# A change to a kernel

A Trainium2 kernel in Tile. Each change is traced through the code before it is run; then its result is given, and at the end why.

## The inputs

From the reference program:

~~~python
D_MODEL = 2048
BATCH = 1
SEQ = 256
DEPTH = 1
MEM_LEN = 256
ATT_HEADS = 8
HEAD_DIM = 128
ATT_WIDTH = ATT_HEADS * HEAD_DIM
IDX_HEADS = 16
IDX_DIM = 64
TOPK_MAX = 256
Q_BLOCK = 128
POOL_WINDOWS = (2, 4, 8, 16)
N_POOL = len(POOL_WINDOWS)
POOL_GROUP = 128
POOL_WIDTH = N_POOL * POOL_GROUP
MEM_HEADS = 4
MEM_WIDTH = MEM_HEADS * HEAD_DIM
N_BRANCH = 3
D_FF = 5632
ALPHA = (2 * DEPTH) ** 0.25
BETA = (8 * DEPTH) ** -0.25
LN_EPS = 1e-5
SPLIT_SIZES = (ATT_WIDTH, ATT_WIDTH, ATT_WIDTH, IDX_HEADS * IDX_DIM, IDX_DIM, IDX_HEADS, POOL_WIDTH, MEM_WIDTH, N_BRANCH * D_MODEL)
SPLIT_IDX = tuple(int(v) for v in np.cumsum(SPLIT_SIZES)[:-1])
D_IN = int(sum(SPLIT_SIZES))
kernel_name = "hybrid_dsa_pool_mem_macaron_deepnorm"
f32 = jnp.float32
_drawn_inputs = setup_inputs
def setup_inputs(seed: int = 0) -> dict:
    key = jax.random.key(seed)
    ks = jax.random.split(key, 21)
    L, D = DEPTH, D_MODEL
    def n(k, shape, scale):
        return jax.random.normal(k, shape, jnp.float32) * scale
    return {
        "x": n(ks[0], (BATCH, SEQ, D), 1.0),
        "mem": n(ks[1], (BATCH, MEM_LEN, D), 1.0),
        "w_ffn1_up": n(ks[2], (L, D, 2 * D_FF), D ** -0.5),
        "w_ffn1_down": n(ks[3], (L, D_FF, D), BETA * D_FF ** -0.5),
        "ln1_g": 1.0 + n(ks[4], (L, D), 0.02),
        "ln1_b": n(ks[5], (L, D), 0.02),
        "w_in": n(ks[6], (L, D, D_IN), D ** -0.5),
        "b_gate": n(ks[7], (L, N_BRANCH * D), 0.1),
        "w_mem_kv": n(ks[8], (L, D, 2 * MEM_WIDTH), D ** -0.5),
        "w_pool": n(ks[9], (L, N_POOL, POOL_GROUP, POOL_GROUP), POOL_GROUP ** -0.5),
        "pool_scale": 1.0 + n(ks[10], (L, POOL_WIDTH), 0.02),
        "w_br_att": n(ks[11], (L, ATT_WIDTH, D), ATT_WIDTH ** -0.5),
        "w_br_pool": n(ks[12], (L, POOL_WIDTH, D), POOL_WIDTH ** -0.5),
        "w_br_mem": n(ks[13], (L, MEM_WIDTH, D), MEM_WIDTH ** -0.5),
        "w_out": n(ks[14], (L, D, D), BETA * D ** -0.5),
        "ln2_g": 1.0 + n(ks[15], (L, D), 0.02),
        "ln2_b": n(ks[16], (L, D), 0.02),
        "w_ffn2_up": n(ks[17], (L, D, 2 * D_FF), D ** -0.5),
        "w_ffn2_down": n(ks[18], (L, D_FF, D), BETA * D_FF ** -0.5),
        "ln3_g": 1.0 + n(ks[19], (L, D), 0.02),
        "ln3_b": n(ks[20], (L, D), 0.02),
    }
def setup_inputs(seed=0):
    import zlib
    import numpy as np
    out = dict(_drawn_inputs(seed))
    spreads = {}
    factors = {'b_gate': 5.65,
     'pool_scale': 166.624,
     'ln2_g': 2.717,
     'ln2_b': 2.872,
     'ln3_g': 24.785,
     'ln3_b': 24.433,
     'mem': 4.005,
     'ln1_b': 3.775,
     'w_mem_kv': 3.942,
     'w_br_mem': 3.864,
     'w_br_att': 6.968}
    for name, (base, spread) in spreads.items():
        noise = np.random.default_rng([zlib.crc32(name.encode()), seed]).standard_normal(out[name].shape)
        drawn = base * np.exp(spread * noise) if base else spread * noise
        out[name] = __import__('jax').numpy.asarray(drawn.astype(out[name].dtype))
    for name, factor in factors.items():
        out[name] = (out[name] * factor).astype(out[name].dtype)
    return out
~~~

## The kernel

This version passes the check below.

~~~python
from contextlib import ExitStack, nullcontext
import numpy as np
import concourse.bass as bass
import concourse.tile as tile
from concourse import mybir
from concourse._compat import with_exitstack
F32 = mybir.dt.float32
F32R = mybir.dt.float32r
AF = mybir.ActivationFunctionType
ALU = mybir.AluOpType
AX = mybir.AxisListType
PSUM = bass.MemoryType.PSUM
DRAM = bass.MemoryType.DRAM
P = 128
SEQ = 256
D_MODEL = 2048
D_FF = 5632
KD = D_MODEL // P
KF = D_FF // P
NFF = D_FF // 512
ND = D_MODEL // 512
ATT_HEADS = 8
IDX_HEADS = 16
MEM_HEADS = 4
TOPK = 64
WINDOWS = (2, 4, 8, 16)
ALPHA = 2.0 ** 0.25
EPS = 1e-5
SCALE = P ** -0.5
BIG = 1e38
TAKEN = -3e38
W_CHUNKS = dict(q=(0, 1), k=(2, 3), v=(4, 5), qi=(6, 7), u=(8,), qm=(9,))
GL0 = 10
PAGES = dict(pg=22, gt=6)
TMPS = 8
HIDDEN = ((0, 4), (4, 8), (8, NFF))
class Layer:
    def __init__(self, ctx, tc):
        self.tc, self.nc = tc, tc.nc
        pool = lambda name, **kw: ctx.enter_context(tc.tile_pool(name=name, bufs=1, **kw))
        self.sb = pool("sb")
        self.ps = pool("ps", space=PSUM)
        self.dram = pool("dram", space=DRAM)
        self.n = 0
        self.waiting = []
        self.back = []
        self.mark = None
    def after_mark(self):
        return self.behind(self.mark)
    def behind(self, ins):
        return nullcontext() if ins is None else self.tc.issue_after(ins.ins)
    def hold(self, page):
        self.mark = self.nc.gpsimd.tensor_copy(self.tile("held", [P, 1], F32, 2), page.bitcast(F32)[:, :1])
    def later(self, stages):
        self.waiting.append(stages)
    def tick(self):
        while self.waiting:
            if next(self.waiting[0], self) is not self:
                return True
            self.waiting.pop(0)
        return False
    def drain(self):
        while self.tick():
            pass
    def tile(self, tag, shape, dt=F32, bufs=1):
        self.n += 1
        return self.sb.tile(shape, dt, name=f"{tag}_{self.n}", tag=tag, bufs=bufs)
    def page(self, dt=F32, tag="pg"):
        return self.tile(tag, [P, 1024], dt, PAGES[tag])
    def pages(self, n, dt=F32R, tags=()):
        return [self.page(dt, tags[i] if i < len(tags) else "pg") for i in range(n)]
    def tmp(self, shape=(P, 512), dt=F32):
        return self.tile("tmp", list(shape), dt, TMPS)
    def acc(self):
        self.n += 1
        return self.ps.tile([P, 512], F32, name=f"acc_{self.n}", tag="ps", bufs=8)
    def tr(self):
        self.n += 1
        return self.ps.tile([P, 512], F32, name=f"tr_{self.n}", tag="ps", bufs=8)
    def split(self, h, l, src):
        self.nc.scalar.copy(h, src)
        self.nc.vector.tensor_sub(l, src, h.bitcast(F32))
    def split_scaled(self, h, l, src, scale):
        self.nc.scalar.activation(h, src, AF.Copy, scale=scale)
        self.nc.vector.scalar_tensor_tensor(l, src, scale, h.bitcast(F32), op0=ALU.mult, op1=ALU.subtract)
    def raw(self, shape=(P, 2, 512)):
        return self.tile("raw", list(shape), F32, 9)
    def load_half(self, src, i):
        raw = self.raw()
        self.nc.sync.dma_start(raw, src[:, 2 * i:2 * i + 2, :])
        return raw
    def halves(self, raw, paged=False):
        if paged:
            h, l = (self.page(F32R).rearrange("p (k n) -> p k n", k=2) for _ in range(2))
        else:
            h = self.tile("wh", [P, 2, 512], F32R, 4)
            l = self.tile("wl", [P, 2, 512], F32R, 4)
        self.split(h, l, raw)
        return h, l
    def load_w(self, src, paged=False, cut=None):
        out = []
        for i in range(2):
            if cut is None:
                out.append(self.halves(self.load_half(src, i), paged))
                continue
            raw = self.raw()
            h = self.tile("wh", [P, 2, 512], F32R, 4)
            l = self.tile("wl", [P, 2, 512], F32R, 4)
            for k in range(2):
                cut(2 * i + k)
                self.nc.sync.dma_start(raw[:, k, :], src[:, 2 * i + k, :])
                self.split(h[:, k, :], l[:, k, :], raw[:, k, :])
            out.append((h, l))
        return out
    def gemm(self, act, w, groups, head=0, tail=0, before=None, cut=None, between=None):
        nc = self.nc
        accs = [self.acc(), self.acc()]
        kts = 4 * groups
        self.products = []
        def step(tt, kt, wh, wl):
            ah, al = act(kt, tt)
            for i, (a, b) in enumerate(((ah, wh), (ah, wl), (al, wh))):
                self.products.append(nc.tensor.matmul(accs[tt], lhsT=a, rhs=b, start=kt == 0 and i == 0,
                                                      stop=kt == kts - 1 and i == 2))
        held = []
        for g in range(groups):
            if before is not None:
                before(g)
            ws = self.load_w(w[g], paged=g < head - 2 or groups - tail <= g < groups - 2,
                             cut=cut if g == 0 else None)
            parts = [(4 * g + kk, ws[kk // 2][0][:, kk % 2, :], ws[kk // 2][1][:, kk % 2, :]) for kk in range(4)]
            held += parts
            if g < head - 1 or groups > g + 1 > groups - tail:
                continue
            if g == head - 1 or g >= groups - tail:
                order = [(tt, part) for tt in range(2) for part in held]
            else:
                order = [(tt, part) for part in held for tt in range(2)]
            for i, (tt, part) in enumerate(order):
                if between is not None and g == head - 1 and i == len(held):
                    between()
                step(tt, *part)
            held = []
            self.tick()
        return accs
    def forms(self, hp, lp):
        nc = self.nc
        a = self.page()
        nc.vector.tensor_add(a, hp.bitcast(F32), lp.bitcast(F32))
        q = a.rearrange("p (j k i t) -> p i j k t", j=2, k=2, i=2)
        f = self.page()
        fv = f.rearrange("p (f k t) -> p f k t", f=4, k=2)
        nc.vector.tensor_sub(fv[:, 0], q[:, 1, 0], q[:, 1, 1])
        nc.vector.tensor_sub(fv[:, 1], fv[:, 0], q[:, 0, 0])
        nc.vector.tensor_sub(fv[:, 2], q[:, 0, 0], q[:, 1, 0])
        nc.vector.tensor_add(fv[:, 3], q[:, 0, 1], fv[:, 1])
        h, l = self.page(F32R), self.page(F32R)
        self.split(h, l, f)
        return h, l
    def pair(self, act, forms, w0, w1, groups, take, done):
        nc = self.nc
        banks, left = {}, {}
        others = range(1, groups)
        def add(bank, lhs, w, close=None):
            fresh = bank not in banks
            if fresh:
                banks[bank] = self.acc()
                left[bank] = {"00": 1, "01": 1, "10": 4, "11": 1}[bank] + 2 * len(others)
            left[bank] -= 1
            for k in range(2):
                ah, al = lhs(k)
                for i, (a, b) in enumerate(((ah, w[0]), (ah, w[1]), (al, w[0]))):
                    nc.tensor.matmul(banks[bank], lhsT=a, rhs=b[:, k, :], start=fresh and k == 0 and i == 0,
                                     stop=(close is not None or left[bank] == 0) and k == 1 and i == 2,
                                     skip_group_check=bank in ("10", "11"))
            if close is not None:
                take(close, banks[bank])
            if left[bank] == 0:
                take(bank, banks[bank])
        def quarter(g, i, j):
            return lambda k: act(4 * g + 2 * j + k, i)
        def form(i):
            return lambda k: tuple(v[:, (2 * i + k) * P:(2 * i + k + 1) * P] for v in forms)
        def whole(g, col, j):
            w = self.halves(self.load_half((w0, w1)[col][g], j))
            for i in range(2):
                add(f"{i}{col}", quarter(g, i, j), w)
        raw = {}
        def one():
            raw["00"] = self.load_half(w0[0], 0)
            raw["01"] = self.load_half(w1[0], 0)
            s = self.halves(raw["00"])
            nc.vector.tensor_add(raw["00"], raw["00"], raw["01"])
            add("10", quarter(0, 0, 0), s, "1")
        def two():
            raw["10"] = self.load_half(w0[0], 1)
            s = self.halves(raw["10"])
            add("00", quarter(0, 0, 1), s)
        def five():
            raw["11"] = self.load_half(w1[0], 1)
            s = self.halves(raw["00"])
            nc.vector.tensor_add(raw["00"], raw["00"], raw["11"])
            add("11", form(0), s, "5")
        def six():
            s = self.halves(raw["00"])
            nc.vector.tensor_add(raw["00"], raw["00"], raw["10"])
            nc.vector.tensor_add(raw["01"], raw["01"], raw["11"])
            add("10", form(1), s, "16")
        def seven():
            s = self.halves(raw["01"])
            add("10", form(2), s, "167")
        def three():
            s = self.halves(raw["11"])
            add("01", form(3), s)
        def four():
            s = self.halves(raw["00"])
            add("10", quarter(0, 1, 1), s)
        units = [[lambda g=g, j=j, col=col: whole(g, col, j) for g in others for j in range(2)] for col in range(2)]
        return ([one, two, five, six, seven], [units[1][0], three, units[1][1], four] + units[1][2:],
                units[0] + [done])
    def stream(self, parts):
        front, middle, back = parts
        behind = self.back
        for i in range(max(len(front), len(behind))):
            for step in behind[i:i + 1] + front[i:i + 1]:
                step()
        self.back = back
        for i, step in enumerate(middle):
            step()
            if i > 1:
                self.tick()
    def flush(self):
        for step in self.back:
            step()
        self.back = []
    def act_pages(self, hp, lp):
        def act(kt, tt):
            s = slice((kt % 4) * 256 + tt * P, (kt % 4) * 256 + tt * P + P)
            return hp[kt // 4][:, s], lp[kt // 4][:, s]
        return act
    def transpose4(self, src):
        t = self.tr()
        for i in range(4):
            self.nc.tensor.transpose(t[:, i * P:(i + 1) * P], src[:, i * P:(i + 1) * P], self.ident)
        return t
    @staticmethod
    def part(page, tt):
        return page.rearrange("p (k t) -> p k t", k=4)[:, :, tt * P:(tt + 1) * P]
    def to_feature(self, src, hpage, lpage, tt, scale=None):
        t = self.transpose4(src).rearrange("p (k t) -> p k t", k=4)
        h, l = self.part(hpage, tt), self.part(lpage, tt)
        if scale is None:
            self.split(h, l, t)
        else:
            self.split_scaled(h, l, t, scale)
    def load_split_T(self, src, hp, lp, i, queue, page=None):
        raw = self.raw((P, 1024)) if page is None else page
        queue.dma_start(raw, src[:, 4 * i:4 * i + 4, :].rearrange("p k t -> p (k t)"))
        self.split(hp[i], lp[i], raw)
    def ffn(self, xh, xl, w_up, w_down, resid, g, b, finish, before_last=None, before=None, cut=None,
            filler=None, between=None):
        nc = self.nc
        act = self.act_pages(xh, xl)
        norm = Norm(self, resid, g, b)
        forms = None
        def place(ts, ph, pl):
            for tt in range(2):
                self.to_feature(ts[tt], ph, pl, tt)
                yield
        def up(j, hh, hl):
            s = {}
            def take(name, bank):
                if name in ("1", "5", "16", "167"):
                    s[name] = self.tmp()
                    nc.scalar.copy(s[name], bank)
                if name == "16":
                    nc.vector.tensor_sub(s["16"], s["5"], s["16"])
                elif name == "01":
                    nc.vector.tensor_add(s["16"], bank, s["16"])
                elif name == "11":
                    nc.vector.tensor_sub(s["167"], bank, s["167"])
                elif name == "00":
                    nc.vector.tensor_add(s["1"], bank, s["1"])
                elif name == "10":
                    s["10"] = bank
            def done():
                gated((s["1"], s["10"]), (s["16"], s["167"]), hh, hl)
            return self.pair(act, forms, w_up[j], w_up[NFF + j], 4, take, done)
        def gated(a, u, hh, hl):
            ph, pl = self.page(F32R), self.page(F32R)
            ts = [self.tmp(), self.tmp()]
            for tt, t in enumerate(ts):
                nc.scalar.activation(t, a[tt], AF.Tanh, scale=0.5)
                nc.vector.scalar_tensor_tensor(t, t, 1.0, a[tt], op0=ALU.add, op1=ALU.mult)
                nc.vector.scalar_tensor_tensor(t, t, 0.25, u[tt], op0=ALU.mult, op1=ALU.mult)
            self.later(place(ts, ph, pl))
            hh.append(ph)
            hl.append(pl)
        for lo, hi in HIDDEN:
            hh, hl = [], []
            for j in range(lo, hi):
                if j == 0:
                    a = self.gemm(act, w_up[0], 4, head=4 if before is None else 0, before=before, cut=cut,
                                  between=between)
                    u = self.gemm(act, w_up[NFF], 4)
                    forms = self.forms(xh[0], xl[0])
                    gated(a, u, hh, hl)
                else:
                    self.stream(up(j, hh, hl))
            last = hi == NFF
            if lo == 0:
                self.hold(hh[1])
                norm.load()
            if last:
                self.hold(hh[0])
                norm.load_scales()
            w = [w_down[n][lo:hi] for n in range(ND)]
            norm.add(self.act_pages(hh, hl), w, hi - lo, lo == 0, last, before_last,
                     3 if before_last is None else 2, self.forms(hh[0], hl[0]))
        norm.finish(finish, filler)
    def project_norm(self, act, w, groups, resid, g, b, finish):
        norm = Norm(self, resid, g, b)
        norm.load()
        norm.load_scales()
        norm.add(act, w, groups, True, True, None, 4)
        return norm.finish(finish, defer=True)
    def norm_to_feature(self, dram):
        def finish():
            hp = self.pages(ND)
            lp = self.pages(ND)
            self.out_pages = (hp, lp)
            def sink(tt, n, zz):
                self.to_feature(zz, hp[n], lp[n], tt)
                self.nc.gpsimd.dma_start(dram[tt * P:(tt + 1) * P, 512 * n:512 * n + 512], zz)
            return sink
        return finish
    def softmax(self, s, src, m):
        nc = self.nc
        st = self.tile("sm", [P, 4], F32, 4)
        nc.vector.tensor_reduce(st[:, 0:1], src, axis=AX.X, op=ALU.max, negate=True)
        nc.scalar.activation(s, src, AF.Exp, bias=st[:, 0:1], accum_out=st[:, 1:2])
        nc.vector.reciprocal(st[:, 2:3], st[:, 1:2])
        nc.vector.tensor_scalar(s, s, st[:, 2:3], None, op0=ALU.mult)
    def mm3(self, out, ah, al, bh, bl, start=True, stop=True):
        for i, (a, b) in enumerate(((ah, bh), (ah, bl), (al, bh))):
            self.nc.tensor.matmul(out, lhsT=a, rhs=b, start=start and i == 0, stop=stop and i == 2)
    def attend_heads(self, heads, qh, ql, kh, kl, vh, vl, oh, ol, base, causal, bias=None):
        nc = self.nc
        o = [None]
        def probabilities(i):
            out = []
            for tt in range(2):
                m = P if causal and tt == 0 else 2 * P
                qs = slice(i * 256 + tt * P, i * 256 + tt * P + P)
                ks = slice(i * 256, i * 256 + m)
                sc = self.tr()
                self.mm3(sc[:, :m], qh[:, qs], ql[:, qs], kh[:, ks], kl[:, ks])
                s = self.tile("s1", [P, 256], F32, 4)
                if bias is not None:
                    dist, msel = bias
                    nc.vector.scalar_tensor_tensor(s[:, :m], dist[:, tt, :m], 2.0 ** -(base + i + 1), sc[:, :m],
                                                   op0=ALU.mult, op1=ALU.add)
                    nc.vector.tensor_tensor(s[:, :m], s[:, :m], msel[:, tt, :m], op=ALU.min)
                    self.softmax(s[:, :m], s[:, :m], m)
                else:
                    self.softmax(s[:, :m], sc[:, :m], m)
                out.append((s, m))
            return out
        def turn(probs):
            pt = self.tr()
            for tt, (s, m) in enumerate(probs):
                for st in range(m // P):
                    c = (st * 2 + tt) * P
                    nc.tensor.transpose(pt[:, c:c + P], s[:, st * P:(st + 1) * P], self.ident)
            ph = self.tile("pt", [P, 2, 256], F32R, 2)
            pl = self.tile("pt", [P, 2, 256], F32R, 2)
            if causal:
                for st in range(2):
                    self.split(ph[:, st, st * P:], pl[:, st, st * P:], pt[:, st * 384:st * 256 + 256])
            else:
                self.split(ph.rearrange("p a t -> p (a t)"), pl.rearrange("p a t -> p (a t)"), pt)
            return ph, pl
        def weigh(i, ph, pl):
            if i % 2 == 0:
                o[0] = self.tr()
            oo = o[0][:, (i % 2) * 256:(i % 2) * 256 + 256]
            for st in range(2):
                t0 = P if causal and st else 0
                vs = slice(st * 512 + i * P, st * 512 + i * P + P)
                self.mm3(oo[:, t0:], vh[:, vs], vl[:, vs], ph[:, st, t0:], pl[:, st, t0:],
                         start=st == 0, stop=st == 1)
            if i % 2:
                c = slice((i - 1) * 256, (i + 1) * 256)
                self.split(oh[:, c], ol[:, c], o[0])
        probs, turned = {}, {}
        for i in range(heads + 2):
            if i >= 2:
                weigh(i - 2, *turned.pop(i - 2))
            if 1 <= i <= heads:
                turned[i - 1] = turn(probs.pop(i - 1))
            if i < heads:
                probs[i] = probabilities(i)
            yield
class Norm:
    def __init__(self, layer, resid, g, b):
        self.layer, self.nc = layer, layer.nc
        self.resid, self.g, self.b = resid, g, b
    def load(self):
        L = self.layer
        self.z = [L.page(tag="gt") for _ in range(ND)]
        with L.after_mark():
            for n in range(ND):
                for tt in range(2):
                    L.mark = self.nc.gpsimd.dma_start(self.z[n][:, 512 * tt:512 * tt + 512],
                                                      self.resid[tt * P:(tt + 1) * P, 512 * n:512 * n + 512])
    def load_scales(self):
        L = self.layer
        self.gb = [L.page(tag="gt" if i < 2 else "pg") for i in range(ND)]
        with L.after_mark():
            for n in range(ND):
                for i, v in enumerate((self.g, self.b)):
                    L.mark = self.nc.gpsimd.dma_start(
                        self.gb[n][:, 512 * i:512 * i + 512],
                        bass.AP(tensor=v.tensor, offset=v.offset + 512 * n, ap=[[0, P], [1, 512]]))
    def add(self, act, w, groups, first, last, before_last, tail, forms=None):
        L, nc = self.layer, self.nc
        if last:
            self.stats = [L.tile("stats", [P, ND, 6], F32, 2) for _ in range(2)]
        fresh = first
        def z(n, tt):
            return self.z[n][:, 512 * tt:512 * tt + 512]
        def whole(n):
            end = last and n == ND - 1
            accs = L.gemm(act, w[n], groups, tail=tail if end else 0, before=before_last if end else None)
            for tt in range(2):
                if fresh:
                    nc.vector.scalar_tensor_tensor(z(n, tt), z(n, tt), ALPHA, accs[tt], op0=ALU.mult, op1=ALU.add)
                else:
                    nc.vector.tensor_add(z(n, tt), z(n, tt), accs[tt])
                if last:
                    nc.vector.bn_stats(self.stats[tt][:, n, :], z(n, tt))
        def take(n):
            begun = set() if fresh else {"00", "01", "10", "11"}
            def on(name, bank):
                to = {"1": "00", "5": "01", "16": "01", "167": "11"}.get(name, name)
                zz = z(n + int(to[1]), int(to[0]))
                if to not in begun:
                    nc.vector.scalar_tensor_tensor(zz, zz, ALPHA, bank, op0=ALU.mult,
                                                   op1=ALU.subtract if name == "167" else ALU.add)
                    begun.add(to)
                else:
                    (nc.vector.tensor_sub if name in ("16", "167") else nc.vector.tensor_add)(zz, zz, bank)
                if last and name == to:
                    nc.vector.bn_stats(self.stats[int(to[0])][:, n + int(to[1]), :], zz)
            return on
        for n in range(0, ND, 2):
            if forms is None or last and n == ND - 2:
                L.flush()
                whole(n)
                whole(n + 1)
            else:
                L.stream(L.pair(act, forms, w[n], w[n + 1], groups, take(n), lambda: None))
    def finish(self, finish, filler=None, defer=False):
        L, nc = self.layer, self.nc
        mark = L.products[-12] if defer else None
        if filler is not None:
            filler()
        sink = finish()
        def rows(tt, mv, ins):
            with L.tc.high_priority() if filler is None else nullcontext():
                for n in range(ND):
                    zz = self.z[n][:, 512 * tt:512 * tt + 512]
                    nc.vector.scalar_tensor_tensor(zz, zz, mv[:, 0:1], self.gb[n][:, :512],
                                                   op0=ALU.subtract, op1=ALU.mult)
                    nc.vector.scalar_tensor_tensor(zz, zz, mv[:, 6:7], self.gb[n][:, 512:],
                                                   op0=ALU.mult, op1=ALU.add)
                    with L.behind(ins):
                        sink(tt, n, zz)
        for tt in range(2):
            with L.tc.high_priority() if filler is None else nullcontext():
                mv = L.tile("mv", [P, 8], F32, 2)
                nc.vector.bn_aggr(mv[:, 0:2], self.stats[tt])
                nc.vector.tensor_scalar(mv[:, 2:3], mv[:, 1:2], EPS, None, op0=ALU.add)
                nc.gpsimd.tensor_tensor(mv[:, 3:4], mv[:, 2:3], L.mhalf, op=ALU.pow)
                nc.vector.scalar_tensor_tensor(mv[:, 4:5], mv[:, 3:4], mv[:, 3:4], mv[:, 2:3],
                                               op0=ALU.mult, op1=ALU.mult)
                nc.vector.tensor_scalar(mv[:, 5:6], mv[:, 4:5], -0.5, 1.5, op0=ALU.mult, op1=ALU.add)
                nc.vector.tensor_mul(mv[:, 6:7], mv[:, 3:4], mv[:, 5:6])
            if tt and defer:
                return lambda: rows(1, mv, L.products[-1])
            rows(tt, mv, mark)
@with_exitstack
def layer_kernel(ctx: ExitStack, tc: tile.TileContext, x, xT, memT, up1, down1, w_in, w_kw, b_gate, w_kv, w_pool,
                 pool_scale, br_att, br_pool, br_mem, w_out, up2, down2, ln, consts, band_c, out):
    nc = tc.nc
    L = Layer(ctx, tc)
    L.ident = L.tile("ident", [P, P])
    nc.gpsimd.dma_start(L.ident, consts[:, 2048:2176])
    L.mhalf = L.tile("mhalf", [P, 1])
    nc.gpsimd.memset(L.mhalf, -0.5)
    pscale = L.tile("pscale", [P, 4])
    nc.gpsimd.dma_start(pscale, pool_scale)
    h1_d = L.dram.tile([SEQ, D_MODEL], F32, name="h1_d")
    h2_d = L.dram.tile([SEQ, D_MODEL], F32, name="h2_d")
    xh = L.pages(ND)
    xl = L.pages(ND)
    x0 = L.page(tag="gt")
    idle = L.tile("s1", [P, 512], mybir.dt.bfloat16, 4)
    nc.vector.memset(idle, 0.0)
    nothing = L.tr()
    for i in range(10):
        nc.tensor.matmul(nothing, lhsT=idle[:, :P], rhs=idle, start=i == 0, stop=i == 9)
    mem = ([], [])
    def load_mem(g):
        for _ in range(2 if g < 2 else 0):
            for p in mem:
                p.append(L.page(F32R))
            L.load_split_T(memT, *mem, len(mem[0]) - 1, nc.scalar)
    def feature_chunk(accs, scale=None):
        ph, pl = L.page(F32R), L.page(F32R)
        ts = [L.tmp(), L.tmp()]
        for tt, t in enumerate(ts):
            if scale is None:
                nc.scalar.copy(t, accs[tt])
            else:
                nc.scalar.activation(t, accs[tt], AF.Copy, scale=scale)
        def place():
            for tt in range(2):
                L.to_feature(ts[tt], ph, pl, tt)
            yield
        L.later(place())
        return ph, pl
    def token_chunk(accs):
        ph, pl = L.page(F32R), L.page(F32R)
        for tt in range(2):
            c = slice(512 * tt, 512 * tt + 512)
            L.split(ph[:, c], pl[:, c], accs[tt])
        return ph, pl
    mem_kv = []
    def mem_gemm(i):
        return (feature_chunk, token_chunk)[i](L.gemm(L.act_pages(*mem), w_kv[i], 4))
    def load_x(g):
        if g:
            L.load_split_T(xT, xh, xl, g, nc.sync, L.page(tag="gt"))
    def load_x0(k):
        c = slice(256 * k, 256 * k + 256)
        nc.sync.dma_start(x0[:, c], xT[:, k, :])
        L.split(xh[0][:, c], xl[0][:, c], x0[:, c])
    L.ffn(xh, xl, up1, down1, x, ln[0], ln[1], L.norm_to_feature(h1_d), load_mem, load_x, load_x0,
          lambda: mem_kv.append(mem_gemm(0)))
    hh, hl = L.out_pages
    act = L.act_pages(hh, hl)
    mem_kv.append(mem_gemm(1))
    km, vm = mem_kv
    def proj(name, i=0):
        return L.gemm(act, w_in[W_CHUNKS[name][i]], 4)
    dc = L.page()
    with L.after_mark():
        nc.gpsimd.dma_start(dc, consts[:, :1024])
    dist = dc[:, :512].rearrange("p (a s) -> p a s", a=2)
    cm = dc[:, 512:].rearrange("p (a s) -> p a s", a=2)
    kwh, kwl = L.pages(2), L.pages(2)
    for i in range(2):
        raw = L.raw((P, 1024))
        nc.sync.dma_start(raw, w_kw[:, i, :])
        L.split(kwh[i], kwl[i], raw)
    ki = L.page(F32R)
    L.zeroed = nc.vector.memset(ki.bitcast(F32), 0.0)
    kw_ps = L.tr()
    for kt in range(KD):
        c = slice((kt % 8) * P, (kt % 8) * P + P)
        t = slice((kt % 4) * 256, (kt % 4) * 256 + 256)
        L.mm3(kw_ps[:, :256], kwh[kt // 8][:, c], kwl[kt // 8][:, c], hh[kt // 4][:, t], hl[kt // 4][:, t],
              start=kt == 0, stop=kt == KD - 1)
    kw = L.tile("s1", [P, 256], F32, 4)
    nc.scalar.copy(kw, kw_ps[:, :256])
    kwsh, kwsl = L.tile("s1", [P, 256], F32R, 4), L.tile("s1", [P, 256], F32R, 4)
    L.split(kwsh[:64, :], kwsl[:64, :], kw_ps[:64, :256])
    both = L.tile("both", [64, P], F32R)
    for i in range(2):
        with L.behind(L.zeroed):
            nc.vector.tensor_copy(both[:, 64 * i:64 * i + 64], L.ident[:64, :64])
    kb_ps = L.tr()
    for i, v in enumerate((kwsh, kwsl)):
        nc.tensor.matmul(kb_ps[:, 256 * i:256 * i + 256], lhsT=both, rhs=v[:64, :], start=True, stop=True)
    for i in range(2):
        r, c = slice(64 * i, 64 * i + 64), slice(256 * i, 256 * i + 256)
        nc.scalar.copy(ki[r, c], kb_ps[r, :256])
        nc.vector.tensor_copy(ki[r, 512 + 256 * i:768 + 256 * i], kb_ps[r, 256:])
    kih, kil = (ki[:, 512 * i:512 * i + 512].rearrange("p (a s) -> p a s", a=2) for i in range(2))
    wts = L.tile("wts", [P, 2, IDX_HEADS])
    wt_ps = L.tr()
    for tt in range(2):
        nc.tensor.transpose(wt_ps[:, tt * P:tt * P + P], kw[:, tt * P:tt * P + P], L.ident)
        nc.vector.tensor_scalar(wts[:, tt, :], wt_ps[:, tt * P + 64:tt * P + 64 + IDX_HEADS], IDX_HEADS ** -0.5, None,
                                op0=ALU.mult)
    sel = L.page()
    score = sel[:, :512].rearrange("p (a s) -> p a s", a=2)
    msel = sel[:, 512:].rearrange("p (a s) -> p a s", a=2)
    def index_scores(ch, qih, qil):
        for i in range(4):
            for tt in range(2):
                m = P * (tt + 1)
                lg = L.tr()
                qs = slice(i * 256 + tt * P, i * 256 + tt * P + P)
                lgv = lg[:, :2 * m].rearrange("p (a s) -> p a s", a=2)
                L.mm3(lgv, qih[:, qs], qil[:, qs], kih[:, :, :m], kil[:, :, :m])
                rl = L.tmp()
                nc.scalar.activation(rl[:, :2 * m], lg[:, :2 * m], AF.Relu, scale=64 ** -0.5)
                for a in range(2):
                    hd = ch * 8 + i * 2 + a
                    if hd == 0:
                        nc.vector.tensor_scalar(score[:, tt, :m], rl[:, :m], wts[:, tt, 0:1], None, op0=ALU.mult)
                    else:
                        nc.vector.scalar_tensor_tensor(score[:, tt, :m], rl[:, a * m:a * m + m], wts[:, tt, hd:hd + 1],
                                                       score[:, tt, :m], op0=ALU.mult, op1=ALU.add)
            if i % 2:
                yield
    for ch in range(2):
        L.later(index_scores(ch, *feature_chunk(proj("qi", ch))))
    u = token_chunk(proj("u"))
    rc = L.page()
    with L.after_mark():
        nc.gpsimd.dma_start(rc, consts[:, 1024:2048])
    band = [L.page(F32R), L.page(F32R)]
    for i in range(2):
        raw = L.raw((P, 1024))
        with L.after_mark():
            nc.gpsimd.dma_start(raw, band_c[:, i, :])
        nc.vector.tensor_copy(band[i], raw)
    raw = L.tmp()
    with L.after_mark():
        nc.gpsimd.dma_start(raw, w_pool)
    wph, wpl = L.tmp(dt=F32R), L.tmp(dt=F32R)
    L.split(wph, wpl, raw)
    ph, pl = L.page(F32R), L.page(F32R)
    def pooling():
        halves = {}
        for g in range(5):
            if g:
                mx = L.tr()
                L.mm3(mx[:, :256], wph[:, g * P - P:g * P], wpl[:, g * P - P:g * P], *halves.pop(g - 1))
                c = slice(g * 256 - 256, g * 256)
                L.split_scaled(ph[:, c], pl[:, c], mx[:, :256], pscale[:, g - 1:g])
            if g < 4:
                ps = L.tr()
                for st in range(2):
                    for i in range(2):
                        nc.tensor.matmul(ps[:, st * P:256], lhsT=u[i][:, st * 512 + g * P:st * 512 + g * P + P],
                                         rhs=band[st][:, g * 256 + st * P:g * 256 + 256],
                                         start=st == 0 and i == 0, stop=st == 1 and i == 1)
                pooled = L.tile("s1", [P, 256], F32, 4)
                nc.vector.tensor_mul(pooled, ps[:, :256], rc[:, g * 256:g * 256 + 256])
                halves[g] = L.tile("s1", [P, 256], F32R, 4), L.tile("s1", [P, 256], F32R, 4)
                L.split(*halves[g], pooled)
            yield
    L.later(pooling())
    qm = feature_chunk(proj("qm"), SCALE)
    mh, ml = L.page(F32R), L.page(F32R)
    L.later(L.attend_heads(MEM_HEADS, *qm, *km, *vm, mh, ml, 0, False))
    gates = {}
    def gate(c):
        for br in range(3):
            n = br * ND + c
            accs = L.gemm(act, w_in[GL0 + n], 4)
            bg = L.tmp()
            nc.gpsimd.dma_start(bg, bass.AP(tensor=b_gate.tensor, offset=b_gate.offset + 512 * n, ap=[[0, P], [1, 512]]))
            gt = gates[br, c] = L.page(tag="gt")
            for tt in range(2):
                s = gt[:, 512 * tt:512 * tt + 512]
                nc.vector.tensor_add(s, accs[tt], bg)
                nc.scalar.activation(s, s, AF.Tanh, scale=0.5)
    ah, al = L.pages(2), L.pages(2)
    def choose():
        for tt in range(2):
            m = P * (tt + 1)
            work = score[:, tt, :m]
            nc.vector.tensor_tensor(work, work, cm[:, tt, :m], op=ALU.min)
            for r in range(TOPK // 8):
                m8 = L.tile("m8", [P, 8], F32, 2)
                nc.vector.max(m8, work)
                nc.vector.match_replace(work, m8, work, TAKEN)
            nc.vector.tensor_scalar(work, work, -2e38, 2 * BIG, op0=ALU.is_le, op1=ALU.mult)
            nc.vector.scalar_tensor_tensor(msel[:, tt, :m], work, -BIG, cm[:, tt, :m], op0=ALU.add, op1=ALU.min)
    def attend(hf):
        q = feature_chunk(proj("q", hf), SCALE)
        k = feature_chunk(proj("k", hf))
        v = token_chunk(proj("v", hf))
        L.drain()
        if hf == 0:
            choose()
        L.later(L.attend_heads(4, *q, *k, *v, ah[hf], al[hf], 4 * hf, True, (dist, msel)))
    attend(0)
    gate(0)
    attend(1)
    gate(1)
    L.drain()
    yh, yl = [], []
    def branch(c):
        acts = ((L.act_pages(ah, al), br_att, 2), (L.act_pages([ph], [pl]), br_pool, 1),
                (L.act_pages([mh], [ml]), br_mem, 1))
        for br, (a, w, groups) in enumerate(acts):
            accs = L.gemm(a, w[c], groups)
            gt = gates[br, c]
            for tt in range(2):
                s = gt[:, 512 * tt:512 * tt + 512]
                nc.vector.scalar_tensor_tensor(s, s, 1.0, accs[tt], op0=ALU.add, op1=ALU.mult)
        yh.append(L.page(F32R))
        yl.append(L.page(F32R))
        for tt in range(2):
            g = [gates[br, c][:, 512 * tt:512 * tt + 512] for br in range(3)]
            nc.vector.tensor_add(g[0], g[0], g[1])
            nc.vector.tensor_add(g[0], g[0], g[2])
        def place():
            for tt in range(2):
                L.to_feature(gates[0, c][:, 512 * tt:512 * tt + 512], yh[c], yl[c], tt, 0.5)
            yield
        L.later(place())
    branch(0)
    gate(2)
    branch(1)
    gate(3)
    branch(2)
    branch(3)
    rest = L.project_norm(L.act_pages(yh, yl), w_out, 4, h1_d, ln[2], ln[3], L.norm_to_feature(h2_d))
    def finish():
        def sink(tt, n, zz):
            nc.sync.dma_start(out[tt * P:(tt + 1) * P, 512 * n:512 * n + 512], zz)
        return sink
    L.ffn(*L.out_pages, up2, down2, h2_d, ln[4], ln[5], finish, between=rest)
def _w(a):
    k, n = a.shape
    return np.ascontiguousarray(a.reshape(k // 512, 4, P, n // 512, 512).transpose(3, 0, 2, 1, 4))
def _t(a):
    return np.ascontiguousarray(a.T.reshape(-1, P, a.shape[0]).transpose(1, 0, 2))
def _constants():
    f = np.float32
    pos = np.arange(SEQ)
    dist = pos[None, :] - pos[:, None]
    tiles = lambda a: a.reshape(2, P, SEQ).transpose(1, 0, 2).reshape(P, 2 * SEQ)
    cnt = np.minimum(pos[None, :] + 1, np.array(WINDOWS)[:, None])
    rc = np.broadcast_to((f(1.0) / cnt.astype(f)).reshape(1, -1), (P, 4 * SEQ))
    consts = np.concatenate([tiles(dist).astype(f), tiles(np.where(dist <= 0, BIG, -BIG)).astype(f), rc,
                             np.eye(P, dtype=f)], axis=1)
    band = np.stack([((dist <= 0) & (dist > -w)).T * 1.0 for w in WINDOWS])
    band -= np.eye(SEQ)[None] * cnt[:, None, :]
    band = band.reshape(4, 2, P, SEQ).transpose(2, 1, 0, 3).reshape(P, 2, 4 * SEQ)
    return np.ascontiguousarray(consts, dtype=f), np.ascontiguousarray(band, dtype=f)
def kernel(x, mem, w_ffn1_up, w_ffn1_down, ln1_g, ln1_b, w_in, b_gate, w_mem_kv, w_pool, pool_scale, w_br_att,
           w_br_pool, w_br_mem, w_out, ln2_g, ln2_b, w_ffn2_up, w_ffn2_down, ln3_g, ln3_b):
    import concourse.bacc as bacc
    from concourse.bass_utils import run_bass_kernel_spmd
    consts, band = _constants()
    wi = np.asarray(w_in)[0]
    rows = lambda a: np.ascontiguousarray(a.reshape(KD, P, -1).transpose(1, 0, 2))
    arrays = dict(
        x=np.ascontiguousarray(np.asarray(x)[0]),
        xT=_t(np.asarray(x)[0]),
        memT=_t(np.asarray(mem)[0]),
        up1=_w(np.asarray(w_ffn1_up)[0]),
        down1=_w(np.asarray(w_ffn1_down)[0]),
        w_in=_w(np.concatenate([wi[:, :4096], wi[:, 4176:]], axis=1)),
        w_kw=rows(np.concatenate([wi[:, 4096:4160]] + [wi[:, 4160:4176]] * 4, axis=1)).reshape(P, 2, 1024),
        b_gate=np.ascontiguousarray(np.asarray(b_gate)[0]),
        w_kv=_w(np.asarray(w_mem_kv)[0]),
        w_pool=np.ascontiguousarray(np.asarray(w_pool)[0].transpose(1, 0, 2)).reshape(P, 512),
        pool_scale=np.ascontiguousarray(np.asarray(pool_scale)[0].reshape(4, P).T),
        br_att=_w(np.asarray(w_br_att)[0]),
        br_pool=_w(np.asarray(w_br_pool)[0]),
        br_mem=_w(np.asarray(w_br_mem)[0]),
        w_out=_w(np.asarray(w_out)[0]),
        up2=_w(np.asarray(w_ffn2_up)[0]),
        down2=_w(np.asarray(w_ffn2_down)[0]),
    )
    for n, a in zip(("g1", "b1", "g2", "b2", "g3", "b3"), (ln1_g, ln1_b, ln2_g, ln2_b, ln3_g, ln3_b)):
        arrays[n] = np.ascontiguousarray(np.asarray(a)[0])
    arrays["consts"], arrays["band"] = consts, band
    nc = bacc.Bacc("TRN2", target_bir_lowering=False, num_devices=1)
    aps = {n: nc.dram_tensor(f"in_{n}", a.shape, mybir.dt.from_np(a.dtype), kind="ExternalInput").ap()
           for n, a in arrays.items()}
    out = nc.dram_tensor("out_0", (SEQ, D_MODEL), F32, kind="ExternalOutput").ap()
    with tile.TileContext(nc) as tc:
        layer_kernel(tc, aps["x"], aps["xT"], aps["memT"], aps["up1"], aps["down1"], aps["w_in"], aps["w_kw"], aps["b_gate"], aps["w_kv"], aps["w_pool"], aps["pool_scale"], aps["br_att"],
                     aps["br_pool"], aps["br_mem"], aps["w_out"], aps["up2"], aps["down2"],
                     [aps[n] for n in ("g1", "b1", "g2", "b2", "g3", "b3")], aps["consts"], aps["band"], out)
    r = run_bass_kernel_spmd(nc, [{f"in_{n}": a for n, a in arrays.items()}], core_ids=[0])
    return r.results[0]["out_0"].reshape(1, SEQ, D_MODEL)
~~~

## The check

Each version is built for the chip and then run in the instruction-level simulator with its race detector on. The run must end, and the outputs must be finite and agree with the reference within bounds. A version can fail by a data race, a semaphore race, a deadlock, NaN or inf, wrong values, a read of memory that it has not written, or a refusal by the build. The simulator fills memory that was never written with NaN and refuses most reads of bytes that still belong to an earlier tile. Tile gives a tile its slot at its first write; tiles of one tag take their slots in the order in which the code first writes them, while other ready work may be reordered; a deadlock over slots is found when the kernel is built.

## Change 1, to the kernel above

~~~diff
--- before.py
+++ after.py
@@ -126,7 +126,7 @@
         for g in range(groups):
             if before is not None:
                 before(g)
-            ws = self.load_w(w[g], paged=g < head - 2 or groups - tail <= g < groups - 2,
+            ws = self.load_w(w[g], paged=2 <= g < head or g >= groups - tail + 2 > 2,
                              cut=cut if g == 0 else None)
             parts = [(4 * g + kk, ws[kk // 2][0][:, kk % 2, :], ws[kk // 2][1][:, kk % 2, :]) for kk in range(4)]
             held += parts
@@ -224,6 +224,7 @@
         for i in range(max(len(front), len(behind))):
             for step in behind[i:i + 1] + front[i:i + 1]:
                 step()
+            self.tick()
         self.back = back
         for i, step in enumerate(middle):
             step()
@@ -322,7 +323,7 @@
         norm = Norm(self, resid, g, b)
         norm.load()
         norm.load_scales()
-        norm.add(act, w, groups, True, True, None, 4)
+        norm.add(act, w, groups, True, True, None, 3)
         return norm.finish(finish, defer=True)
     def norm_to_feature(self, dram):
         def finish():
@@ -659,17 +660,31 @@
     mh, ml = L.page(F32R), L.page(F32R)
     L.later(L.attend_heads(MEM_HEADS, *qm, *km, *vm, mh, ml, 0, False))
     gates = {}
-    def gate(c):
-        for br in range(3):
-            n = br * ND + c
-            accs = L.gemm(act, w_in[GL0 + n], 4)
-            bg = L.tmp()
-            nc.gpsimd.dma_start(bg, bass.AP(tensor=b_gate.tensor, offset=b_gate.offset + 512 * n, ap=[[0, P], [1, 512]]))
-            gt = gates[br, c] = L.page(tag="gt")
-            for tt in range(2):
-                s = gt[:, 512 * tt:512 * tt + 512]
-                nc.vector.tensor_add(s, accs[tt], bg)
+    def gate(br, c, forms):
+        bg = []
+        for n in (br * ND + c, br * ND + c + 1):
+            bg.append(L.tmp())
+            nc.gpsimd.dma_start(bg[-1], bass.AP(tensor=b_gate.tensor, offset=b_gate.offset + 512 * n,
+                                                ap=[[0, P], [1, 512]]))
+        gt = [L.page(tag="gt") for _ in range(2)]
+        for i in range(2):
+            gates[br, c + i] = gt[i]
+        def take(name, bank):
+            to = {"1": "00", "5": "01", "16": "01", "167": "11"}.get(name, name)
+            tt, i = int(to[0]), int(to[1])
+            s = gt[i][:, 512 * tt:512 * tt + 512]
+            if name in ("1", "5", "10"):
+                nc.vector.tensor_add(s, bank, bg[i])
+            elif name == "167":
+                nc.vector.tensor_sub(s, bg[i], bank)
+            elif name == "16":
+                nc.vector.tensor_sub(s, s, bank)
+            else:
+                nc.vector.tensor_add(s, s, bank)
+            if name == to:
                 nc.scalar.activation(s, s, AF.Tanh, scale=0.5)
+        w = [w_in[GL0 + br * ND + c + i] for i in range(2)]
+        L.stream(L.pair(act, forms, *w, 4, take, lambda: None))
     ah, al = L.pages(2), L.pages(2)
     def choose():
         for tt in range(2):
@@ -691,9 +706,13 @@
             choose()
         L.later(L.attend_heads(4, *q, *k, *v, ah[hf], al[hf], 4 * hf, True, (dist, msel)))
     attend(0)
-    gate(0)
+    forms = L.forms(hh[0], hl[0])
+    gate(0, 0, forms)
+    L.flush()
     attend(1)
-    gate(1)
+    gate(1, 0, forms)
+    gate(2, 0, forms)
+    L.flush()
     L.drain()
     yh, yl = [], []
     def branch(c):
@@ -717,9 +736,10 @@
             yield
         L.later(place())
     branch(0)
-    gate(2)
     branch(1)
-    gate(3)
+    for br in range(3):
+        gate(br, 2, forms)
+    L.flush()
     branch(2)
     branch(3)
     rest = L.project_norm(L.act_pages(yh, yl), w_out, 4, h1_d, ln[2], ln[3], L.norm_to_feature(h2_d))
~~~

### Trace

1. The hunks, in order.
- `gemm`: `paged` picks other groups; tags `pg` (22 slots), `wh`, `wl` (4 each).
- `stream`: one `self.tick()` per trip of the front/behind loop; queued generators write `ps`, `s1`, `pt`, `pg` tiles earlier.
- `project_norm`: `tail` 4 becomes 3.
- `gate(br, c, forms)`: two column chunks through `L.pair`; two `tmp` tiles `bg`, two `gt` pages, banks "00", "01", "10", "11" of tag `ps`.
- After `attend(0)`: `L.forms(hh[0], hl[0])` adds `pg` pages `a`, `f`, `h`, `l`; gate calls regrouped, with `L.flush()`.
- After `branch(1)`: three gates for c = 2, then a flush.

2. `paged`, by caller. Second FFN, `head=4`: g = 2, 3 paged (8 pages), g = 0, 1 fill the 4 `wh` and 4 `wl` slots. All four groups must stay held, since `between` puts the tt = 1 activations behind `L.products[-1]`; they fit. `project_norm`, groups 4, tail 3: g = 0 runs at once (`4 > 1 > 1` is false), g = 1, 2 take 4 `wh`, g = 3 is paged. First FFN, groups 3, tail 2: `g >= 3` never holds; g = 1, 2 take 4 `wh`.

3. Second FFN, groups 3, tail 3: `groups - tail + 2 > 2` is `2 > 2`, false, so six `wh` tiles are held against 4 slots. Does it lock? The fifth tile needs the first released. Its readers are the kt = 0, 1 matmuls into `accs[0]` and `accs[1]`, and those into `accs[1]` do not depend on group 2. Reordering of ready work frees the slot.

4. The arithmetic of `take`, against `up` in the FFN. There, tt 0 of column 0 is "1" + "00", tt 1 is "10", tt 0 of column 1 is "5" − "16" + "01", tt 1 is "11" − "167". Here: "1" writes `bank + bg[0]`, "00" adds; "5" writes `bank + bg[1]`, "16" subtracts, "01" adds; "167" writes `bg[1] - bank`, "11" adds; "10" writes `bank + bg[0]`. Each quarter of the two `gt` pages is written from `bank` and `bg` before it is read as `s`. `left["10"]` = 4 + 6 = 10: `one`, `six`, `seven`, `four` and six units. `Tanh` follows only where `name == to`. The bias offset `512 * (br * ND + c + i)` matches `w_in[GL0 + br * ND + c + i]`. Each VectorE op has one PSUM tensor input, the limit that the Trainium skill, "PSUM — Partial Sum Buffer", sets. The values agree.

5. Tags `gt`, `tmp`, `ps`. `gt`: gates (0,0), (1,0), (2,0) hold 6 of 6. After `branch(1)` only `gates[0, 1]` awaits its `place`, which the new tick after `one` emits. `tmp`: at most 4 `bg` of 8. `ps`: two banks behind, three in front, `o[0]`, leaving two for short-lived `sc` and `pt`. All three fit.

6. Tag `pg` at the end of `attend(0)`, after `L.drain()`. Released: the memory pages, `km`, `vm`, `kwh`, `kwl`, `ki`, the `qi` chunks, `u`, `rc`, `band`, `qm`. Live: `hh`, `hl` 8; `dc` 1; `sel` 1; `ph`, `pl` 2; `mh`, `ml` 2; sum 14. With `q`, `k`, `v`: 20.

7. `forms` on top of 20. `a` is 21, `f` is 22, `h` takes the slot of `a` once the four `fv` lines have read it. `l` is written by `tensor_sub(l, src, h...)` with `src = f`, so it needs a 23rd slot. Can `q` and `k` go first? Their last reader is `probabilities(3)`. The `ps` first writes before it are bank "10", `sc`, bank "00", `pt`, `sc`, bank "11", `o[0]`, `pt`, `sc`, `pt`. Bank "11" opens with `(ah, w[0])`, which reads `h` alone; `o[0]` reads `v`, already written. So `probabilities(3)` runs, four pages return, and `l` gets its slot.

8. `pg` entering `attend(1)`. `gate(0, 0)` ticks 5 times in front and 6 in the middle, enough for the 6 steps of `attend_heads`; `v` and `f` are released, `ah[0]`, `al[0]` are written. Live: 14 + 2 + `h`, `l` = 18. The passing version has 16 here, and 16 + 6 = 22 equals `pg=22`, which supports the count. `PAGES` is not in the diff.

9. First writes in `attend(1)`: the `q` pages by `place` in the first tick of the `k` gemm (20), the `k` pages in the first tick of the `v` gemm (22), then `token_chunk`: `L.split(ph[:, c], pl[:, c], accs[tt])` needs slots 23 and 24. Which of the 22 can be released before `v` is written?
- `h`, `l`, `hh`, `hl`: read up to `gate(2, 2, forms)`.
- `ph`, `pl`, `mh`, `ml`, `ah[0]`, `al[0]`: read up to `branch(3)`.
- `q`, `k`, `dc`, `sel`: last read in `probabilities(3)` of this half.

10. Can `probabilities(3)` run ahead as in step 7? In `gate(1, 0)` the ticks give step 0 after `one`, step 1 after `two`, step 2 after `five`. Step 2 begins with `weigh(0)`: `o[0] = self.tr()`, first written by `self.mm3(oo[:, t0:], vh[:, vs], ...)`, whose first matmul has `lhsT=vh`. That is the page without a slot. The `sc` tiles of `probabilities(2)` and `probabilities(3)` share tag `ps` and are written later in the code, so their first writes come after that of `o[0]`. The accumulators of the later gates and of `branch` stand in the same queue. The cycle is closed: `vh` waits for a `pg` slot, every live `pg` page waits for a `ps` tile behind `o[0]`, and `o[0]` waits for `vh`.

11. The added tick in the FFNs. `done` is the last step behind (trip 6), and `gated` writes `ts` before `self.later(place(...))`, so the tick reads written tiles. `place` only moves earlier, ahead of the reads of `hh[j]`. In `project_norm`, `yh[3]` is placed by the tick after g = 0 of `whole(0)` and first read at g = 3.

12. Weighing. Steps 2 to 5, 7 and 11 close. Steps 8 to 10 give 24 `pg` pages against 22 slots, with the only early release blocked by the order of first writes in tag `ps`. This holds on every schedule, and a deadlock over slots is found when the kernel is built, before any value is computed. The forecast is a deadlock at the `v` pages of `attend(1)`.

Verdict before the run: it deadlocks (chance of passing: 7 in 100).

### Result

The version deadlocked.

~~~text
DeadlockException: Deadlock detected!
Tile pg_1741_8664 (needed by I-8666, InstTensorCopy from kernel.py::81) is waiting for a slot of tag 'pg' of pool 'sb' (bufs=22); all of that tag's slots are held by pg_1144_5779, pg_1145_5780, pg_1146_5781, pg_1147_5782, pg_1148_5783, pg_1149_5784, pg_1150_5785, pg_1151_5786, pg_1192_6047, pg_1208_6134, pg_1341_6763, pg_1342_6764, pg_1392_6979, pg_1393_6980, pg_1394_6981, pg_1396_6983, pg_1549_7696, pg_1550_7697, pg_1677_8332, pg_1678_8333, pg_1709_8498, pg_1710_8499.
Tile tmp_2080_10358 (needed by I-10359, InstDMACopy from kernel.py::667) is waiting for a slot of tag 'tmp' of pool 'sb' (bufs=8); all of that tag's slots are held by tmp_1743_8670, tmp_1825_9044, tmp_1826_9046, tmp_1971_9814, tmp_1972_9816, tmp_2017_10036, tmp_2018_10038, tmp_2079_10356.
Tile wh_1817_8988 (needed by I-8990, InstTensorCopy from kernel.py::81) is waiting for a slot of tag 'wh' of pool 'sb' (bufs=4); all of that tag's slots are held by wh_1803_8905, wh_1806_8922, wh_1809_8934, wh_1814_8970.
Tile raw_1847_9134 (needed by I-9135, InstDMACopy from kernel.py::90) is waiting for a slot of tag 'raw' of pool 'sb' (bufs=9); all of that tag's slots are held by raw_1816_8986, raw_1819_9004, raw_1822_9022, raw_1829_9050, raw_1832_9068, raw_1833_9070, raw_1837_9085, raw_1840_9103, raw_1844_9116.
If the tiles on a line above must be live at the same time, raise bufs= for their tag or give some of them another tag.
  line 802, in kernel: with tile.TileContext(nc) as tc:
~~~

## Trying a fix

Steps 8 to 10 found it: the first line's pg_1741_8664 is a `v` page of `attend(1)`, and its 22 holders include pg_1549_7696 and pg_1550_7697, the retained `forms` pages. Those two can leave tag `pg`; nine `raw` slots of equal size have room.

~~~diff
--- before.py
+++ after.py
@@ -144,5 +144,5 @@
             self.tick()
         return accs
-    def forms(self, hp, lp):
+    def forms(self, hp, lp, kept=False):
         nc = self.nc
         a = self.page()
@@ -155,5 +155,8 @@
         nc.vector.tensor_sub(fv[:, 2], q[:, 0, 0], q[:, 1, 0])
         nc.vector.tensor_add(fv[:, 3], q[:, 0, 1], fv[:, 1])
-        h, l = self.page(F32R), self.page(F32R)
+        if kept:
+            h, l = (self.tile("raw", [P, 1024], F32R, 9) for _ in range(2))
+        else:
+            h, l = self.page(F32R), self.page(F32R)
         self.split(h, l, f)
         return h, l
@@ -707,5 +710,5 @@
         L.later(L.attend_heads(4, *q, *k, *v, ah[hf], al[hf], 4 * hf, True, (dist, msel)))
     attend(0)
-    forms = L.forms(hh[0], hl[0])
+    forms = L.forms(hh[0], hl[0], kept=True)
     gate(0, 0, forms)
     L.flush()
~~~

Entering `attend(1)`, `pg` holds 16 pages, and `q`, `k`, `v` make 22. While the forms are built, 20 plus `a` and `f` is 22 as well. Tag `raw` keeps seven slots; `pair` holds four named tiles and one passing load, so its queue can advance. No slot count or tile size grows. The remaining risks are step 3's six `wh` tiles against four slots and faults that the deadlock hid; passing is likely. Chance of passing: 84 in 100.

The patched version passed the check.

The run confirms that the build finds a slot for every tile and that the values agree; the patched version was not run on a chip. The patch cures the fault: the two kept pages really leave tag `pg`, and no part of the change is undone. It gives up two `raw` slots for staged loads until `gate(2, 2, forms)`. Building new forms after a drained `attend(1)` would be another place to mend, untested here.

## Why change 1 failed

The deciding rule comes from the check's description: a tile takes its slot at its first write, and tiles of one tag are first written in code order. A shortage therefore becomes a deadlock when the release that would cure it stands behind the waiting tile.

The kernel before the change has the same `attend` lines with 16 + 6 = 22 pages, an exact fit, because no `forms` pages are kept across them. The message names no `ps` tile, so that link of the cycle is inferred from the code. The `tmp`, `wh` and `raw` lines likely follow from the same stall.

On a chip. The build stops while the instructions are being ordered, so no program exists and nothing reaches a chip.

The trace in hindsight. Steps 8 to 10 decided it, and their count of 18 + 4 held pages matches the message.

Step 5 is false in one bound: "`tmp`: at most 4 `bg` of 8". The bias loads wait only for a slot and run ahead; the message shows all 8 held, likely all `bg` (1 + 2 + 2 + 2 + 1), with a ninth waiting.

Step 7 is settled: both `forms` pages hold slots. Step 3 rested on reordering of ready work; the patched version keeps six `wh` tiles against 4 slots and builds. The `ps` link in step 10 stays unnamed by the message.

To carry over. When a change keeps tiles alive across a phase that already fills their tag, recount the live tiles at each first write in that phase. At an overflow, test whether every reader that could release enough slots stands behind work that needs the waiting tile, through its data or through a tag's order of first writes.
